# A change to a kernel

A Trainium2 kernel in raw Bass. Each change is traced through the code before it is run; then its result is given, and at the end why.

## The inputs

From the reference program:

~~~python
D_MODEL = 1024
BATCH = 1
SEQ = 256
DEPTH = 2
DEC_BATCH = 8
DEC_SEQ = 8
PAST_LEN = 2048
PAGE_SIZE = 128
MIX_W = D_MODEL
GROUP_W = MIX_W // 4
HEAD_DIM = 64
N_HEADS = GROUP_W // HEAD_DIM
RWKV_DECAY_RANK = 32
RWKV_ICL_RANK = 32
RWKV_GATE_RANK = 64
RWKV_GN_EPS = 64e-5
RWKV_COLS = 3 * GROUP_W + RWKV_DECAY_RANK + RWKV_ICL_RANK + RWKV_GATE_RANK
CONV_K = 4
RG_BLOCKS = N_HEADS
RG_BLOCK_W = GROUP_W // RG_BLOCKS
RG_C = 8.0
RG_COLS = 2 * GROUP_W
GDN_COLS = 4 * GROUP_W + 2 * N_HEADS
GLA_DK = HEAD_DIM // 2
GLA_GATE_RANK = 16
GLA_TAU = 16.0
GLA_COLS = 2 * N_HEADS * GLA_DK + 2 * GROUP_W + GLA_GATE_RANK
IN_COLS = RWKV_COLS + RG_COLS + GDN_COLS + GLA_COLS
D_FF = ((8 * D_MODEL // 3 + 127) // 128) * 128
CHUNK = 64
NORM_EPS = 1e-6
IN_SPLITS = [RWKV_COLS, RWKV_COLS + RG_COLS, RWKV_COLS + RG_COLS + GDN_COLS]
GDN_SPLITS = [3 * GROUP_W, 4 * GROUP_W, 4 * GROUP_W + N_HEADS]
kernel_name = 'hybrid_rwkv7_rglru_gdn_gla_macaron_step'
F32 = jnp.float32
~~~

The reference program's inputs, by name, type and shape:

~~~text
x_prompt: float32 [1, 256, 1024]
x_sample: float32 [8, 8, 1024]
state_rwkv_shift: float32 [2, 8, 896]
state_rwkv_wkv: float32 [2, 8, 4, 64, 64]
state_rglru_conv: float32 [2, 8, 3, 256]
state_rglru_h: float32 [2, 8, 256]
state_gdn_conv: float32 [2, 8, 3, 768]
state_gdn_S: float32 [2, 8, 4, 64, 64]
state_gla_S: float32 [2, 8, 4, 32, 64]
norm_ffn1: float32 [2, 1024]
ffn1_gate: float32 [2, 1024, 2816]
ffn1_up: float32 [2, 1024, 2816]
ffn1_down: float32 [2, 2816, 1024]
norm_mix: float32 [2, 1024]
w_in: float32 [2, 1024, 3224]
w_out: float32 [2, 1024, 1024]
rwkv_mu: float32 [2, 896]
rwkv_w0: float32 [2, 256]
rwkv_w2: float32 [2, 32, 256]
rwkv_a0: float32 [2, 256]
rwkv_a2: float32 [2, 32, 256]
rwkv_g2: float32 [2, 64, 256]
rwkv_k_k: float32 [2, 256]
rwkv_k_a: float32 [2, 256]
rwkv_r_k: float32 [2, 4, 64]
rwkv_ln_w: float32 [2, 256]
rwkv_ln_b: float32 [2, 256]
rg_conv_w: float32 [2, 4, 256]
rg_conv_b: float32 [2, 256]
rg_wa: float32 [2, 4, 64, 64]
rg_ba: float32 [2, 256]
rg_wx: float32 [2, 4, 64, 64]
rg_bx: float32 [2, 256]
rg_lambda: float32 [2, 256]
gdn_conv_w: float32 [2, 4, 768]
gdn_A_log: float32 [2, 4]
gdn_dt_bias: float32 [2, 4]
gdn_norm_w: float32 [2, 64]
gla_g2: float32 [2, 16, 128]
gla_gb: float32 [2, 128]
gla_norm_w: float32 [2, 64]
norm_ffn2: float32 [2, 1024]
ffn2_gate: float32 [2, 1024, 2816]
ffn2_up: float32 [2, 1024, 2816]
ffn2_down: float32 [2, 2816, 1024]
norm_final: float32 [1024]
~~~

## The kernel

This version passes the check below. Parts that the changes do not touch are left out, as marked.

~~~python
from contextlib import ExitStack
import numpy as np
import concourse.bass as bass
from concourse import mybir
F32, F32R, U32 = mybir.dt.float32, mybir.dt.float32r, mybir.dt.uint32
ACT = mybir.ActivationFunctionType
ALU = mybir.AluOpType
D, DEPTH, SEQ, DECB, DECT = 1024, 2, 256, 8, 8
TOK = SEQ + DECB * DECT
GW, HD, NH, DK = 256, 64, 4, 32
CH = 64
NC = TOK // CH
DEC = NC - 1
FF = 2816
KT, FT = D // 128, FF // 128
# ... lines 16 to 20 left out
RING = 4
FFN_UNITS = 3 * FT
IN_TILES = 26
IN0 = FFN_UNITS
OUT0 = IN0 + IN_TILES
FFN2 = OUT0 + KT
UNITS = FFN2 + FFN_UNITS
# ... lines 28 to 31 left out
T_RW, T_SMALL, T_GDN, T_GLA, T_RG, T_Z, T_GT, T_RGG = 0, 3, 8, 14, 18, 20, 22, 24
# ... lines 33 to 37 left out
LATE = 14
def raw_places():
    place, nth, last = [], [], []
    held = {}
# ... lines 42 to 51 stand in the diff
        mine.append(u)
# ... lines 53 to 56 left out
    at, out = 0, {}
# ... lines 58 to 70 left out
SIN, SINN = columns([("shift", 7 * 8), ("rgc", 2 * 8 * 3), ("h", 2 * 8), ("gc", 6 * 8 * 3)])
SOUT, SOUTN = columns([("shift", 7 * 9), ("rgc", 2 * 9 * 3), ("h", 2 * 9), ("gc", 6 * 9 * 3)])
MST, MSTN = columns([("rw", 2 * NSEQ * 64), ("gdn", 2 * NSEQ * 64), ("gla", NSEQ * 64)])
# ... lines 74 to 96 stand in the diff
    def upto(self, layer, k=None):
        return layer * self.n + (self.n if k is None else k)
# ... lines 99 to 101 left out
class Stage:
    def __init__(self, whole, at):
        self.sem, self.whole, self.at = whole.sem, whole, at
    def upto(self, layer, k=None):
        return self.whole.upto(layer, self.at)
# ... lines 107 to 111 left out
        self.eng, self.own, self.layer, self.last, self.wait = eng, own, layer, None, wait
    def __call__(self, ins, sig=None):
# ... lines 114 to 117 left out
    def settle(self):
        self.wait(self.eng, *self.last)
def program(nc, xT, wts, par, cst, sin, mst, yT, sout, mout):
    with ExitStack() as ctx:
# ... lines 122 to 139 left out
        chain = sb("chain", [128, 2 * 4 * 128 + 4 * 64])
# ... lines 141 to 147 left out
        ar = sb("ar", [128, 80 * TOK])
        ps = ctx.enter_context(nc.psum_tensor("ps", [128, 8, 512], F32))
        def A(u, n, pat=None, **kw):
            v = ar[:, u * TOK:u * TOK + n]
            return v.rearrange(pat, **kw) if pat else v
        def P(name, i=0, n=1):
            return pr[:, PAR[name][0] + i:PAR[name][0] + i + n]
# ... lines 155 to 157 left out
        PT = "q (p t) -> q p t"
        CP = "q (c p t) -> q c p t"
        rw_g, rw_bonus, rP = (A(u, 640, PT, p=2) for u in (0, 2, 4))
        kkr = A(6, 1280, "q (c p k t) -> q c p k t", c=NC, p=2, k=2)
        BE = A(10, 1280, "q (c p k t) -> q c p k t", c=NC, p=2, k=2)
        CD = A(14, 1280, "q (c p k t) -> q c p k t", c=NC, p=2, k=2)
        rVt, kLt, bLt = (A(u, 640, CP, c=NC, p=2) for u in (18, 20, 22))
        gz, eG, kbe, qe = (A(u, 640, PT, p=2) for u in (24, 26, 28, 30))
        KQ = A(32, 1280, "q (c p k t) -> q c p k t", c=NC, p=2, k=2)
        bvt, gkdt = (A(u, 640, CP, c=NC, p=2) for u in (36, 38))
# ... lines 168 to 171 left out
        rgg = A(50, 640, PT, p=2)
# ... lines 173 to 186 stand in the diff
        lqe = A(74, 320)
        lVt = A(75, 640, CP, c=NC, p=2)
        lkt = A(77, 320, "q (c p t) -> q c p t", c=NC, p=2)
# ... lines 190 to 200 stand in the diff
        UM = {g: A(u, 1024, "q (p s v) -> q p s v", p=2, s=DECB) for g, u in ((0, 10), (1, 14))}
# ... lines 202 to 205 left out
        dec_out = [v[:, 0:256].rearrange("q (k p t) -> q k p t", k=2, p=2) for v in (rstd, A(72, 256))]
# ... lines 207 to 210 left out
        Mrw, Mgdn = mstate("rw"), mstate("gdn")
        Mgla = mstate("gla", 1)[:, 0]
        chain_of = [chain[:, 512 * i:512 * i + 512].rearrange("q (c p v) -> q c p v", c=4, p=2) for i in range(2)]
        chain_l = chain[:, 1024:1280].rearrange("q (c v) -> q c v", c=4)
# ... lines 215 to 217 left out
        tri = C("tri").rearrange("q (d k t) -> q d k t", d=2, k=2)
        lev = C("lev").rearrange("q (l t) -> q l t", l=7)
        sel = P("glag", 0, 256).rearrange("q (p m) -> q p m", p=2)
        wrg = [P("wa", 0, 128).rearrange("q (p m) -> q p m", p=2), P("wx", 0, 128).rearrange("q (p m) -> q p m", p=2)]
        half = [slice(0, 64), slice(64, 128)]
        I64 = [lev[half[b], 0, :] for b in range(2)]
        def seqs(v, pad, first=0, n=DECT):
            at = (pad + SEQ) if pad else SEQ
            flat = v[..., at:at + DECB * (DECT + pad)]
            if len(v.shape) == 2:
                return flat.rearrange("q (s t) -> q s t", s=DECB)[:, :, first:first + n]
            return flat.rearrange("q p (s t) -> q p s t", s=DECB)[:, :, :, first:first + n]
        def chunked(v):
            return v.rearrange("q p (c t) -> q c p t", c=NC)
# ... lines 232 to 241 left out
        def banks(bank, runs, w=64):
            lo, hi = runs
            flat = ps[:, bank:bank + 3, :].rearrange("q b t -> q (b t)") if bank <= 5 else \
                ps[:, bank:8, :].rearrange("q b t -> q (b t)")
            return flat[:, lo * w:hi * w].rearrange("q (u t) -> q u t", u=hi - lo)
        DEC_BANK = (6, 4, 3)
        OUT_NTH = {2: 1, 0: 2, 1: 3}
        def blocks(level):
            return 10 if level <= 2 else 8
# ... lines 251 to 255 left out
        hi_ready, lo_ready = signal("hi_ready", UNITS), signal("lo_ready", UNITS)
        unit_used = signal("unit_used", UNITS)
        v_step, a_step, g_step = signal("v_step", V_STEPS), signal("a_step", A_STEPS), signal("g_step", G_STEPS)
# ... lines 259 to 263 left out
        S = {}
# ... lines 265 to 272 left out
        def apart(eng, s, value):
            eng.wait_ge(s.sem, value).then_inc(passed.sem, 1)
        def plain(eng, s, value):
            eng.wait_ge(s.sem, value)
        def on(eng, layer, s, k=None):
            s = S[s] if isinstance(s, str) else s
            apart(eng, s, s.upto(layer, k)) if eng.engine in OWN_WAITS else eng.wait_ge(s.sem, s.upto(layer, k))
# ... lines 280 to 287 left out
        def _(sp):
            def load(unit, i=0):
                s = RAW_PLACE[unit]
                sp.dma_start(raw[:, s, :], wts[bass.ds(i * RING + unit, 1), :, :].rearrange("n p c -> (n p) c")) \
                    .then_inc(raw_in[s].sem, 16)
            def load_x(s):
                sp.dma_start(x[:, 2 * s:2 * s + 2, :], xT[:, 2 * s:2 * s + 2, :]).then_inc(x_in[s].sem, 16)
            def one(unit):
                sp.wait_ge(lo_ready.sem, RAW_LAST[unit] + 1)
                load(unit)
            def stream(first, end):
                with sp.Fori(0, (end - first) // RING) as i:
                    for u in range(first, first + RING):
                        sp.wait_ge(lo_ready.sem, i * RING + u - RING + 1)
                        load(u, i)
                for u in range(first + (end - first) // RING * RING, end):
                    sp.wait_ge(lo_ready.sem, u - RING + 1)
# ... lines 305 to 312 left out
            sp.dma_start(cs[:], cst).then_inc(const_in.sem, 16)
            done = RING
# ... lines 315 to 332 stand in the diff
                sp.dma_start(yT[:, 2 * s:2 * s + 2, :], x[:, 2 * s:2 * s + 2, :]).then_inc(y_out.sem, 16)
            sp.wait_ge(y_out.sem, 64)
        @block.tensor
        def _(pe):
            def put(ins, name):
                ins.then_inc(S[name].sem, 1)
                S[name].one_more()
# ... lines 340 to 345 left out
            def tile_mm(layer, n, bank, i=0):
                pe.wait_ge(lo_ready.sem, layer * UNITS + i * RING + n + 1)
# ... lines 348 to 411 left out
            def cht(v, c, p, b):
                return v[half[b], p, c * CH:(c + 1) * CH]
# ... lines 414 to 450 left out
            def to_rows(src, bank, name):
                def f(c, p, b):
                    u = c * 2 + p
                    return pe.matmul(ps[half[b], bank + u // 8, (u % 8) * 64:(u % 8) * 64 + 64], cht(src, c, p, b), I64[b],
                                     start=True, stop=True)
# ... lines 456 to 465 stand in the diff
# ... lines 466 to 532 left out
            def rg_gate(layer, g):
# ... lines 534 to 541 left out
                put(ins, "rg_mm")
# ... lines 543 to 555 stand in the diff
                for m in range(blocks(l)):
# ... lines 557 to 572 left out
            def recurrences(layer):
# ... lines 574 to 580 stand in the diff
                            on(pe, layer, "R0T", g + 1)
# ... lines 582 to 584 left out
                        for p in range(2):
# ... lines 586 to 598 stand in the diff
# ... lines 599 to 605 left out
                    for g in range(2):
                        on(pe, layer, ("rU", "gU")[g], c + 1)
                        for p in range(2):
# ... lines 609 to 616 stand in the diff
# ... lines 617 to 625 left out
            def gla_within(layer):
                for c in range(NC):
                    for p in range(2):
                        for b in range(2):
# ... lines 630 to 636 stand in the diff
                            pe.matmul(ps[half[b], 4 + p, c * CH:(c + 1) * CH], chain_l[r, c, :], lqe[r, c * CH:(c + 1) * CH],
# ... lines 638 to 648 left out
            def output(layer, g):
                on(pe, layer, ("rU", "gU")[g])
                on(pe, layer, ("rM", "gM")[g])
# ... lines 652 to 658 stand in the diff
                            terms.append(lambda b: (rVt[half[b], c, p, :], CD[half[b], c, p, 1, :]))
# ... lines 660 to 768 left out
        def _(act):
# ... lines 770 to 812 left out
            for layer in range(DEPTH):
                st = Steps(act, a_step, layer, plain)
                def say(ins, name):
                    return st(ins, S[name])
# ... lines 817 to 835 left out
                def ahead(*ms):
                    for m in ms:
                        split_hi(layer, IN0 + RING + m)
# ... lines 839 to 844 stand in the diff
                ahead(1, 2)
                act.preload_act_table_set("sigmoid_and_others")
                act.wait_ge(S["xm"].sem, S["xm"].upto(layer, 1))
# ... lines 848 to 850 left out
                act.wait_ge(in_read.sem, in_read.upto(layer, T_SMALL + 1))
                say(act.activation(small[0:NH, :], small[0:NH, :], ACT.Sigmoid), "beta")
                act.wait_ge(S["kkraw"].sem, S["kkraw"].upto(layer))
# ... lines 854 to 875 left out
                act.wait_ge(S["kk_sum"].sem, S["kk_sum"].upto(layer))
# ... lines 877 to 885 left out
                act.wait_ge(S["gla_ab"].sem, S["gla_ab"].upto(layer))
                st(act.activation(ltm, ltm, ACT.Exp, scale=-1.0))
                st.settle()
                say(act.activation(lnt[R, :], lnt[R, :], ACT.Ln, bias=C("one")[R]), "sp_dt")
# ... lines 890 to 895 stand in the diff
                st(act.activation(kLt[:].rearrange("q c p t -> q (c p) t"), banks(4, (0, 10)), ACT.Copy))
# ... lines 897 to 900 left out
                act.wait_ge(S["Gb_mm"].sem, S["Gb_mm"].upto(layer))
# ... lines 902 to 906 left out
                act.wait_ge(S["conv"].sem, S["conv"].upto(layer, 4))
# ... lines 908 to 913 left out
                act.wait_ge(S["conv"].sem, S["conv"].upto(layer))
# ... lines 915 to 917 left out
                act.wait_ge(S["Gdiff"].sem, S["Gdiff"].upto(layer))
# ... lines 919 to 922 left out
                act.wait_ge(S["gdn_sum"].sem, S["gdn_sum"].upto(layer))
                for k in range(4):
                    st(act.activation(gsq[:, k, :], ps[:, 4 + k, 0:TOK], ACT.Ln, bias=C("e12")))
                st.settle()
                say(act.activation(gsq[:], gsq[:], ACT.Exp, scale=-0.5), "gdn_rn")
                ahead(16, 17)
                inverse_t(0, 4)
                act.wait_ge(S["gq"].sem, S["gq"].upto(layer))
                say(act.activation(kq[:, :, :, 1, :], chunked(cq[:, 0:2, :]), ACT.Copy), "kq_q")
                ahead(18, 19, 20)
                inverse_t(0, 5)
                ahead(21)
                on(act, layer, "gdn_rows_mm", 1)
# ... lines 936 to 942 stand in the diff
# ... lines 943 to 967 left out
                act.wait_ge(S["rg_y"].sem, S["rg_y"].upto(layer))
# ... lines 969 to 976 left out
                for c in range(NC):
# ... lines 978 to 984 stand in the diff
# ... lines 985 to 987 left out
                    elif c == 3:
                        act.wait_ge(S["rg_b2"].sem, S["rg_b2"].upto(layer))
                        say(act.activation(rgb[:], rgt[:], ACT.Sqrt), "rg_b")
                def take_out(g):
                    on(act, layer, "out_mm", OUT_NTH[g])
                    say(act.activation(yo[g][:], ps[:, 2 * g:2 * g + 2, 0:TOK], ACT.Copy), "yo")
# ... lines 994 to 1000 stand in the diff
                on(act, layer, "o_ready", 1)
# ... lines 1002 to 1019 left out
                for name in ("shift_kept", "gc_kept", "rgc_kept", "rg_kept"):
# ... lines 1021 to 1026 stand in the diff
                norm_split(layer, 2, "n2")
# ... lines 1028 to 1032 left out
            for n, k in enumerate((KT - 1, *range(KT - 1))):
                act.wait_ge(x_new.sem, DEPTH * 24 - KT + n + 1)
                act.activation(nsq[:, k, :], x[:, k, :], ACT.Square).then_inc(sq_ready.sem, 1)
            act.wait_ge(sum_mm.sem, DEPTH * 3 + 1)
            act.activation(lnt[:], ps[:, 7, 0:TOK], ACT.Ln, bias=C("e6"), scale=1.0 / D).then_inc(a_step.sem, 1)
            act.wait_ge(a_step.sem, DEPTH * A_STEPS + 1)
            act.activation(rstd[:], lnt[:], ACT.Exp, scale=-0.5).then_inc(rstd_ready.sem, 1)
            act.wait_ge(state_out.sem, DEPTH * 32)
        @block.vector
        def _(ve):
# ... lines 1043 to 1081 left out
            for layer in range(DEPTH):
                st = Steps(ve, v_step, layer, plain)
                def say(ins, name):
                    return st(ins, S[name])
# ... lines 1086 to 1104 left out
                def ahead(*ms):
                    for m in ms:
                        split_lo(layer, IN0 + RING + m)
                def rw_mix(lo, hi):
# ... lines 1109 to 1113 left out
                    for k in range(lo, hi):
                        st(stt(xm[:, k, 0:SEQ], xm[:, k, 0:SEQ], P("mu", k), rwp[:, k, 1:1 + SEQ], ALU.mult, ALU.add))
                        say(stt(seqs(xm[:, k, :], 0), seqs(xm[:, k, :], 0), P("mu", k), seqs(rwp[:, k, :], 1, 1), ALU.mult, ALU.add), "xm")
# ... lines 1117 to 1123 stand in the diff
                    st.settle()
# ... lines 1125 to 1138 left out
                def rw_scaled():
                    on(ve, layer, "kk_rn")
                    st(tt(kk[:], kk[:], rsq[:], ALU.mult))
                    st.settle()
# ... lines 1143 to 1148 stand in the diff
                def rw_gain():
                    ve.wait_ge(S["rk_sum"].sem, S["rk_sum"].upto(layer))
# ... lines 1151 to 1196 left out
                def gdn_decays():
                    on(ve, layer, "Gc_mm")
                    say(ve.tensor_copy(Gc, ps[:, 4, 0:10].rearrange("q (c p) -> q c p", c=NC)), "Gc")
# ... lines 1200 to 1207 stand in the diff
                def gdn_keys():
# ... lines 1209 to 1211 left out
                def gdn_scaled():
                    ve.wait_ge(S["bb_mm"].sem, S["bb_mm"].upto(layer))
# ... lines 1214 to 1220 stand in the diff
                    on(ve, layer, "kq")
# ... lines 1222 to 1224 left out
                    on(ve, layer, "eGd")
# ... lines 1226 to 1237 stand in the diff
                def gla_decay():
                    ve.wait_ge(S["gla_ln"].sem, S["gla_ln"].upto(layer))
# ... lines 1240 to 1264 left out
                def gla_last():
# ... lines 1266 to 1268 left out
                    st(tt(lqe, gla[:, 0, :], lB, ALU.mult))
# ... lines 1270 to 1281 stand in the diff
                    on(ve, layer, "KQ_mm")
# ... lines 1283 to 1300 left out
                def rg_scan():
# ... lines 1302 to 1315 left out
                    ve.wait_ge(S["rg_h"].sem, S["rg_h"].upto(layer))
# ... lines 1317 to 1322 left out
                def turn(g, n):
                    st.settle()
# ... lines 1325 to 1356 stand in the diff
                            rg_root()
# ... lines 1358 to 1380 left out
                def gated(g):
# ... lines 1382 to 1385 left out
                    else:
                        gate = gz if g == 1 else gt
# ... lines 1388 to 1394 stand in the diff
                        v = M[:, :, 1:, :].rearrange("q p s v -> q p (s v)")
# ... lines 1396 to 1491 left out
# ... lines 1492 to 1498 stand in the diff
# ... lines 1499 to 1516 left out
# ... lines 1517 to 1523 stand in the diff
# ... lines 1524 to 1547 left out
        def _(gp):
            for layer in range(DEPTH):
                st = Steps(gp, g_step, layer, apart)
                def say(ins, name):
                    return st(ins, S[name])
# ... lines 1553 to 1570 left out
                def edge(buf, pad, name, dims):
                    st(gp.memset(buf[:, :, 0:pad], 0.0))
                    src = si[:, SIN[name][0]:SIN[name][0] + SIN[name][1]].rearrange("q (k s t) -> q k s t", k=dims, s=DECB)
# ... lines 1574 to 1594 stand in the diff
                    on(gp, layer, "lE", l)
# ... lines 1596 to 1648 stand in the diff
                            ins = gp.tensor_tensor(v, v, d_, ALU.mult)
                            say(ins, "dec_decay") if p else st(ins)
                    else:
                        on(gp, layer, "leB")
                        on(gp, layer, "out_mm", OUT_NTH[2])
# ... lines 1654 to 1661 stand in the diff
                say(gp.tensor_copy(ho[:, :, 1:], seqs(ri, 0, DECT - 1, 1).rearrange("q p s t -> q p (s t)")), "rg_kept")
                sm = C("seqm").unsqueeze(2).broadcast_to([128, DECB, 64])
                for g in range(3):
# ... lines 1665 to 1673 left out
                    for j, (dst, src) in enumerate(srcs):
# ... lines 1675 to 1680 stand in the diff
# ... lines 1681 to 1689 left out
def constants(norm_final):
    c = np.zeros((128, CSTN), np.float32)
    def put(name, a):
        at, n = CST[name]
        c[:, at:at + n] = np.asarray(a, np.float32).reshape(-1, n)
# ... lines 1695 to 1701 left out
    lev = [s == t]
# ... lines 1703 to 1711 left out
    at, n = CST["nf"]
# ... lines 1713 to 1730 left out
        for m, at in enumerate(TILE_COL):
# ... lines 1732 to 1734 left out
        for at, src, n in ((0, b0, NH), (32, b0 + NH, NH), (64, GLA_GD, 16)):
# ... lines 1736 to 1739 left out
    def put(name, a):
        at, n = PAR[name]
        par[:, :, at:at + n] = a.reshape(L, 128, n)
# ... lines 1743 to 1756 left out
        at = PAR["glag"][0] + 64 * h
# ... lines 1758 to 1769 left out
        at, n = MST[name]
# ... lines 1771 to 1780 left out
        at, w = SOUT[name]
# ... lines 1782 to 1784 left out
        at, w = MST[name]
        p = w // NSEQ // 64
        return mo[:, :, at:at + w].reshape(L, 128, p, NSEQ, 64).transpose(0, 3, 2, 1, 4).reshape(L, NSEQ, NH, dk, 64)
    st = [small_of("shift", 7, 1), matrix_of("rw", 64).transpose(0, 1, 2, 4, 3), small_of("rgc", 2, 3), small_of("h", 2, 1),
          small_of("gc", 6, 3), matrix_of("gdn", 64), matrix_of("gla", DK)]
# ... lines 1790 to 1800 left out
~~~

## The check

Each version is built for the chip and then run in the instruction-level simulator with its race detector on. The run must end, and the outputs must be finite and agree with the reference within bounds. A version can fail by a data race, a semaphore race, a deadlock, NaN or inf, wrong values, a read of memory that it has not written, or a refusal by the build. The simulator fills memory that was never written with NaN and refuses most reads of bytes that still belong to an earlier tile.

## Change 1, to the kernel above

~~~diff
--- before.py
+++ after.py
@@ -42,10 +42,10 @@
     for u in range(DEPTH * UNITS):
         n = u % UNITS
         s = u % RING
-        if IN0 + LATE <= n < IN0 + IN_TILES:
+        if IN0 + LATE <= n < OUT0 + 6:
             s = (n - IN0) % 2
-        elif OUT0 <= n < OUT0 + RING:
-            s = (0, 1, 3, 3)[n - OUT0]
+        elif OUT0 + 6 <= n < OUT0 + KT:
+            s = n - OUT0 - 4
         mine = held.setdefault(s, [])
         place.append(s)
         last.append(mine[-1] if mine else -1)
@@ -74,23 +74,23 @@
 RWP = 1 + SEQ + DECB * (1 + DECT)
 CVP = 3 + SEQ + DECB * (3 + DECT)
 MIX_SIGNALS = {
-    "padded": ("pads", "chain_zero", "rg_pads"), "xm": 7, "lora_in": 1, "lora_mm": 3, "sg": 2, "ra": 2,
+    "padded": ("pads", "rg_pads"), "xm": 7, "lora_in": 1, "lora_mm": 3, "sg": 2, "ra": 2,
     "rw_gc": 2, "shift_kept": 1, "kkraw": 2, "kk_sq": 1, "rkr": 2, "head_sums": ("kk_sum", "rk_sum", "gdn_sum"), "cum": 2, "prev": 1,
-    "rw_P": 1, "kk_rn": 1, "rb": 1, "rw_ops": 1, "kPi": 1, "bPi": 1, "bonus": 1, "kbL": 4,
+    "rw_P": 1, "kk_rn": 1, "rb": 1, "rw_ops": 1, "kPi": 1, "bPi": 1, "bonus": 1,
     "rw_pairs": 2, "rw_pairs_read": 6,
     "rw_rows_mm": 3, "rw_rows": 1, "conv": 6, "gdn_act": ("beta", "sp_dt", "cqk", "gsq", "cq", "gdn_rn"),
     "gates": 1, "gcum": 1, "gdn_spread": ("Gb_mm", "Gc_mm", "bb_mm"), "Gb": 2, "eG": 1,
-    "gdn_keys": ("Gc", "Gdiff", "Glast", "gq", "kq", "vb", "kd"), "kq_q": 1, "E": 1, "eGd": 1, "EM": 4, "KQ_mm": 1, "KQ": 3, "gdn_rows_mm": 2, "gdn_rows": 1, "gc_kept": 1,
+    "gdn_keys": ("Gc", "Gdiff", "Glast", "gq", "kq0", "kq", "vb", "kd"), "kq_q": 1, "E": 1, "eGd": 1, "KQ_mm": 1, "KQ": 3, "gdn_rows_mm": 2, "gdn_rows": 1, "gc_kept": 1,
     "gla_z": 1, "gla_log": ("gla_ab", "gla_ln"), "gla_min": 1, "At_zero": 1, "lD": 6, "lE": 6, "lqs": 6,
     "lks": 6, "gla_lev": 7, "gla_take": 14, "lBl": 1, "leB": 1, "lkd": 1, "gla_rows_mm": 2, "gla_rows": 1,
     "xc": 2, "rg_mm": 2, "rg_gates": 4, "sp_lam": 1, "rg_y": 2, "rg_a": 1, "rg_b2": 1, "rg_b": 1, "rg_h": 2,
-    "rg_kept": 1, "rgc_kept": 1, "lS_mm": 1, "lS": 4, "o_ready": 4, "o_hi": 4, "o_lo": 4, "LB0": 6, "LB1": 6, "inv_mm0": 10, "inv_mm1": 10, "XY0": 11, "XY1": 11, "T0": 5, "T1": 5,
-    "R0_mm": 2, "R0T": 2, "rR_mm": 5, "gR_mm": 5, "rR": 5,
+    "rg_kept": 1, "rgc_kept": 1, "lS_mm": 1, "lS": 4, "o_ready": 4, "o_hi": 4, "o_lo": 4, "eye0": 1, "eye1": 1, "inv_mm0": 10, "inv_mm1": 10, "XY0": 11, "XY1": 11, "T0": 5, "T1": 5,
+    "R0_mm": 2, "R0T": 2, "rR_mm": 5, "gR_mm": 4, "rR": 5,
     "gR": 5, "rU_mm": 5, "gU_mm": 5, "rU": 5, "gU": 5, "rM_mm": 4, "gM_mm": 4, "rM": 8, "gM": 8, "out_mm": 3,
     "yo": 3, "yo_dec": 3, "ysq0": 1, "ysq1": 1, "ysq2": 1, "yrs": 2, "mean_mm": 1, "mean_read": 1, "var_mm": 3, "VM": 6, "dec_mm": 3,
     "dec_decay": 3, "var_read": 2, "dec_add": 3, "sq_sum": 3,
 }
-V_STEPS, A_STEPS, G_STEPS = 121, 32, 16 + 3 * 6
+V_STEPS, A_STEPS, G_STEPS = 123, 32, 12 + 3 * 6
 class Signal:
     def __init__(self, ctx, nc, name, n=1):
         self.sem, self.n, self.given, self.name = ctx.enter_context(nc.semaphore(name)), n, 0, name
@@ -173,14 +173,13 @@
         rwp = A(52, 7 * RWP, PT, p=7)
         xm = A(60, 7 * TOK, PT, p=7)
         sg, cum, Pinv = (A(u, 640, PT, p=2) for u in (67, 69, 71))
-        Pprev, kmod, bPi, kPi, bL, kL, kk = (A(u, 640, PT, p=2) for u in (26, 28, 30, 32, 34, 36, 38))
+        Pprev, kmod, bPi, kPi, kk = (A(u, 640, PT, p=2) for u in (26, 28, 30, 32, 38))
         ra, rsq, rtm = (A(u, 640, PT, p=2) for u in (47, 49, 40))
         gcp = A(73, 6 * CVP, PT, p=6)
         cq = A(52, 6 * TOK, PT, p=6)
         gsq = A(60, 4 * TOK, PT, p=4)
         Gb, Gd, kd, vb = (A(u, 640, PT, p=2) for u in (67, 71, 60, 77))
         E = A(69, 640, CP, c=NC, p=2)
-        EM = KQ
         kq = A(73, 1280, "q (c p k t) -> q c p k t", c=NC, p=2, k=2)
         Gc = tiny[:, 0:10].rearrange("q (c p) -> q c p", c=NC)
         At = A(68, 640, "q (p c t) -> q p c t", p=2, c=NC)
@@ -190,11 +189,13 @@
         lE, lkd, ltm, lmin = (A(u, 320) for u in (66, 79, 24, 25))
         lB = lnt[:]
         lqs, lks = [A(62, 320), A(63, 320)], [A(64, 320), A(65, 320)]
-        xc, rr, ri, rga, rgb, rgt = (A(u, 640, PT, p=2) for u in (52, 54, 56, 58, 52, 47))
+        xc, rr, ri, rga, rgb, rgt = (A(u, 640, PT, p=2) for u in (52, 54, 56, 70, 52, 47))
         slots = raw[:].rearrange("q s c -> q (s c)")
-        Y, X, Tm = ([slots[:, at:at + 640].rearrange("q (m s) -> q m s", m=10) for at in ats]
-                    for ats in ((2048, 1408), (2688, 768), (3328, 128)))
-        LB = [A(u, 640, "q (m s) -> q m s", m=10) for u in (58, 70)]
+        Y, X, Tm = ([v.rearrange("q (m s) -> q m s", m=10) for v in vs]
+                    for vs in ((slots[:, 2048:2688], A(58, 640)), (slots[:, 2688:3328], chain[:, 0:640]),
+                               (slots[:, 3328:3968], chain[:, 640:1280])))
+        low = [v[:].rearrange("q c p k t -> q (c p) k t")[:, :, 0, :] for v in (BE, KQ)]
+        bar = A(56, 128, "q (d t) -> q d t", d=2)
         RR = [A(u, 640, CP, c=NC, p=2) for u in (60, 64)]
         UU = [A(u, 640, CP, c=NC, p=2) for u in (62, 66)]
         VM = {g: A(u, 1024, "q (p s v) -> q p s v", p=2, s=DECB) for g, u in ((0, 6), (2, 52))}
@@ -315,18 +316,13 @@
             for layer in range(DEPTH):
                 late = layer * UNITS + IN0 + LATE
                 stream(done, late)
-                held = layer * UNITS + OUT0 + 2
+                held = layer * UNITS + OUT0 + 6
                 for u in range(late, held):
                     one(u)
-                apart(sp, S["XY0"], S["XY0"].upto(layer))
-                one(held)
-                one(held + 1)
                 apart(sp, S["rU_mm"], S["rU_mm"].upto(layer))
-                apart(sp, S["gU_mm"], S["gU_mm"].upto(layer))
+                for u in range(held, held + 2 + RING):
+                    one(u)
                 done = held + 2 + RING
-                sp.wait_ge(lo_ready.sem, held + 2)
-                for u in range(held + 2, done):
-                    load(u)
             stream(done, DEPTH * UNITS)
             for s in range(4):
                 sp.wait_ge(x_new.sem, DEPTH * 24 + 2 * s + 2)
@@ -456,10 +452,9 @@
                 put(each(f), name)
             def rw_rows(layer):
                 on(pe, layer, "rw_pairs_read")
-                on(pe, layer, "kbL")
                 to_rows(xm[:, 4:6], 2, "rw_rows_mm")
-                to_rows(kL, 4, "rw_rows_mm")
-                to_rows(bL, 6, "rw_rows_mm")
+                to_rows(kPi, 4, "rw_rows_mm")
+                to_rows(bPi, 6, "rw_rows_mm")
             def gdn_sums(layer):
                 on(pe, layer, "gsq")
                 on(pe, layer, "Gc")
@@ -543,13 +538,12 @@
             def inverse_unit(g, m, b):
                 return ps[half[b], 2 * (1 - g) + m // 8, (m % 8) * 64:(m % 8) * 64 + 64]
             def inverse_t(layer, g, l):
-                on(pe, layer, f"LB{g}", l + 1)
                 on(pe, layer, f"XY{g}", 2 * l)
                 if l == 1:
                     on(pe, layer, *(("rw_rows",) if g == 0 else (in_read,)))
                 for m in range(blocks(l)):
                     for b in range(2):
-                        ins = pe.matmul(inverse_unit(g, m, b), LB[g][half[b], m], X[g][half[b], m], start=True, stop=True)
+                        ins = pe.matmul(inverse_unit(g, m, b), low[g][half[b], m], X[g][half[b], m], start=True, stop=True)
                 put(ins, f"inv_mm{g}")
             def inverse_y(layer, g, l):
                 on(pe, layer, f"T{g}", l)
@@ -574,7 +568,6 @@
                 on(pe, layer, "XY0")
                 on(pe, layer, "XY1")
                 on(pe, layer, "gla_rows")
-                on(pe, layer, "chain_zero")
                 for c in range(NC):
                     for g in range(2):
                         if c == DEC:
@@ -586,13 +579,21 @@
                             for b in range(2):
                                 o = ps[half[b], g, p * 64:p * 64 + 64]
                                 if c == DEC:
-                                    a_, r_ = dec_out[g][half[b], 0, p, :], I64[b]
-                                else:
-                                    a_, r_ = (kkr[half[b], c, p, 0, :] if g == 0 else cht(kbe, c, p, b)), chain_of[g][half[b], c, p, :]
-                                ins = pe.matmul(o, a_, r_, start=True, stop=(g == 1))
+                                    ins = pe.matmul(o, dec_out[g][half[b], 0, p, :], I64[b], start=True, stop=(g == 1))
+                                elif c:
+                                    a_ = kkr[half[b], c, p, 0, :] if g == 0 else cht(kbe, c, p, b)
+                                    ins = pe.matmul(o, a_, chain_of[g][half[b], c, p, :], start=True, stop=(g == 1))
                                 if g == 0:
-                                    ins = pe.matmul(o, CD[half[b], c, p, 0, :], rVt[half[b], c, p, :], start=False, stop=True)
-                        put(ins, ("rR_mm", "gR_mm")[g])
+                                    ins = pe.matmul(o, CD[half[b], c, p, 0, :], rVt[half[b], c, p, :], start=(c == 0), stop=True)
+                        if c or g == 0:
+                            put(ins, ("rR_mm", "gR_mm")[g])
+                    if c < DEC:
+                        for p in range(2):
+                            for b in range(2):
+                                o = ps[half[b], 6, p * 64:p * 64 + 64]
+                                pe.matmul(o, kLt[half[b], c, p, :], rVt[half[b], c, p, :], start=(p == 0), stop=False, skip_group_check=True)
+                                if c:
+                                    pe.matmul(o, I64[b], chain_of[0][half[b], c, p, :], start=False, stop=False, skip_group_check=True)
                     for g in range(2):
                         on(pe, layer, ("rR", "gR")[g], c + 1)
                         for p in range(2):
@@ -609,8 +610,8 @@
                             for b in range(2):
                                 o = ps[half[b], 6 + g, p * 64:p * 64 + 64]
                                 if g == 0:
-                                    pe.matmul(o, kLt[half[b], c, p, :], rVt[half[b], c, p, :], start=True, stop=False)
-                                    ins = pe.matmul(o, bLt[half[b], c, p, :], UU[0][half[b], c, p, :], start=False, stop=True)
+                                    ins = pe.matmul(o, bLt[half[b], c, p, :], UU[0][half[b], c, p, :], start=False, stop=True,
+                                                    skip_group_check=True)
                                 else:
                                     ins = pe.matmul(o, gkdt[half[b], c, p, :], UU[1][half[b], c, p, :], start=True, stop=True)
                         put(ins, ("rM_mm", "gM_mm")[g])
@@ -630,7 +631,7 @@
                             pe.matmul(ps[half[b], 4 + p, c * CH:(c + 1) * CH], lVt[half[b], c, p, :], At[half[b], p, c, :],
                                       start=(c == 0), stop=(c == DEC), skip_group_check=True)
             def gla_between(layer):
-                for c in range(DEC):
+                for c in range(1, DEC):
                     for p in range(2):
                         for b in range(2):
                             r = slice(DK * (2 * p + b), DK * (2 * p + b) + DK)
@@ -652,7 +653,7 @@
                 for c in range(NC):
                     for p in range(2):
                         terms = []
-                        if c < DEC:
+                        if 0 < c < DEC:
                             terms.append(lambda b: (chain_of[g][half[b], c, p, :],
                                                     kkr[half[b], c, p, 1, :] if g == 0 else cht(qe, c, p, b)))
                         if g == 0:
@@ -839,6 +840,10 @@
                 def inverse_t(g, l):
                     on(act, layer, f"inv_mm{g}", 2 * l - 1)
                     say(act.activation(Tm[g][:, 0:blocks(l), :], banks(2 * (1 - g), (0, blocks(l))), ACT.Copy), f"T{g}")
+                def eye(g):
+                    if g == 0:
+                        act.wait_ge(lo_ready.sem, layer * UNITS + IN0 + LATE)
+                    say(act.activation(Y[g], lev[:, 0, :].unsqueeze(1).broadcast_to([128, 10, CH]), ACT.Copy), f"eye{g}")
                 def decode_out(g):
                     on(act, layer, "R0_mm", g + 1)
                     say(act.activation(rstd[:, 0:256] if g == 0 else A(72, 256), ps[:, 6 + g, 0:256], ACT.Copy), "R0T")
@@ -890,6 +895,7 @@
                 say(act.activation(tiny[:, 11:13], tiny[:, 11:13], ACT.Ln, bias=C("one")), "sp_lam")
                 say(act.activation(ltm, ltm, ACT.Ln, bias=C("one")), "gla_ln")
                 ahead(7, 8, 9)
+                eye(0)
                 on(act, layer, "rw_rows_mm", 1)
                 st(act.activation(rVt[:].rearrange("q c p t -> q (c p) t"), banks(2, (0, 10)), ACT.Copy))
                 on(act, layer, "rw_rows_mm", 2)
@@ -936,7 +942,9 @@
                 st(act.activation(bvt[:].rearrange("q c p t -> q (c p) t"), banks(4, (0, 10)), ACT.Copy))
                 on(act, layer, "gdn_rows_mm", 2)
                 say(act.activation(gkdt[:].rearrange("q c p t -> q (c p) t"), banks(6, (0, 10)), ACT.Copy), "gdn_rows")
-                ahead(22, 23)
+                ahead(22)
+                eye(1)
+                ahead(23, 24, 25)
                 def gla_scale(l):
                     n = TOK if l <= 3 else SEQ
                     on(act, layer, "lD", l)
@@ -978,7 +986,13 @@
                     on(act, layer, "rR_mm", c + 1)
                     say(act.activation(RR[0][:, c], ps[:, 0, 0:128].rearrange("q (p t) -> q p t", p=2), ACT.Copy), "rR")
                     on(act, layer, "rU_mm", c + 1)
-                    say(act.activation(UU[0][:, c], ps[:, 2, 0:128].rearrange("q (p t) -> q p t", p=2), ACT.Copy, scale=-1.0), "rU")
+                    say(act.activation(UU[0][:, c], ps[:, 2, 0:128].rearrange("q (p t) -> q p t", p=2), ACT.Copy), "rU")
+                    if c < DEC:
+                        on(act, layer, "rM_mm", c + 1)
+                        t_ = c * CH + CH - 1
+                        for p in range(2):
+                            dst = chain_of[0][:, c + 1, p, :] if c + 1 < DEC else Mrw[:, p, 0, :]
+                            say(act.activation(dst, ps[:, 6, p * 64:p * 64 + 64], ACT.Copy, scale=rP[:, p, t_:t_ + 1]), "rM")
                     if c == 0:
                         st(act.activation(gz[:], gz[:], ACT.Silu))
                     elif c == 1:
@@ -994,7 +1008,6 @@
                 def square(g):
                     say(act.activation(ysq[g][:], yo[g][:], ACT.Square), f"ysq{g}")
                 take_out(2)
-                ahead(24, 25)
                 on(act, layer, "yo_dec", OUT_NTH[2])
                 square(2)
                 take_out(0)
@@ -1021,6 +1034,7 @@
                     on(act, layer, name)
                 act.dma_start(sout[bass.ds(layer, 1), :, :].rearrange("a q n -> (a q) n"), so[:]).then_inc(state_out.sem, 16)
                 on(act, layer, "dec_add")
+                on(act, layer, "dec_decay")
                 for name in ("rM", "gM", "lS"):
                     on(act, layer, name)
                 act.dma_start(mout[bass.ds(layer, 1), :, :].rearrange("a q n -> (a q) n"), ms[:]).then_inc(state_out.sem, 16)
@@ -1117,7 +1131,7 @@
                     st.settle()
                 def rw_keys_raw():
                     for p in range(2):
-                        say(ts(kk[:, p, :], xm[:, 2 + p, :], P("kk", p), None, ALU.mult), "kkraw")
+                        say(ts(kk[:, p, :], xm[:, 2 + p, :], P("kk", p), -1.0, ALU.mult, ALU.mult), "kkraw")
                 def rw_keys():
                     st(ts(tiny[:, 13:15], P("ka", 0, 2), -1.0, 1.0, ALU.mult, ALU.add))
                     on(ve, layer, "ra")
@@ -1143,6 +1157,8 @@
                     say(tt(ra[:], kk[:], ra[:], ALU.mult), "rb")
                     on(ve, layer, "rw_P")
                     st(tt(kkr[:, :, :, 0, :], chunked(kk), chunked(Pprev), ALU.mult))
+                    on(ve, layer, "rb")
+                    say(stt(bPi[:], ra[:], -1.0, Pinv[:], ALU.mult, ALU.mult), "bPi")
                 def rw_rest():
                     say(tt(kkr[:, :, :, 1, :], chunked(xm[:, 0:2, :]), chunked(rP), ALU.mult), "rw_ops")
                     say(tt(kPi[:], kmod[:], Pinv[:], ALU.mult), "kPi")
@@ -1200,8 +1216,11 @@
                     on(ve, layer, "Gb")
                     on(ve, layer, "Gc")
                     st(tt(E[:], chunked(Gb), Gc.unsqueeze(3).broadcast_to([128, NC, 2, CH]), ALU.subtract))
-                    st.settle()
-                    say(ts(E[:], E[:], 0.0, None, ALU.min), "Gdiff")
+                    st(ts(bar, tri[:, :, 1, :], 1e30, -1e30, ALU.mult, ALU.add))
+                    st.settle()
+                    e_ = E[:].rearrange("q c p t -> q (c p) t")
+                    st(tt(e_[:, 0:8, :], e_[:, 0:8, :], bar[:, 0, :].unsqueeze(1).broadcast_to([128, 8, CH]), ALU.min))
+                    say(tt(e_[:, 8:10, :], e_[:, 8:10, :], bar[:, 1, :].unsqueeze(1).broadcast_to([128, 2, CH]), ALU.min), "Gdiff")
                     on(ve, layer, "bPi")
                     gl = list(last_minus(Gd, Gb, True))
                     st(gl[0]); say(gl[1], "Glast")
@@ -1214,7 +1233,9 @@
                     ve.wait_ge(S["cq"].sem, S["cq"].upto(layer))
                     st.settle()
                     on(ve, layer, "gc_kept")
-                    say(tt(kq[:, :, :, 0, :], chunked(cq[:, 2:4, :]), ps[:, 4:6, 0:TOK].rearrange("q p (c t) -> q c p t", c=NC), ALU.mult), "kq")
+                    for p in range(2):
+                        say(stt(kq[:, :, p, 0, :], cq[:, 2 + p, :].rearrange("q (c t) -> q c t", c=NC), -1.0,
+                                ps[:, 4 + p, 0:TOK].rearrange("q (c t) -> q c t", c=NC), ALU.mult, ALU.mult), ("kq0", "kq")[p])
                     say(tt(vb[:], cq[:, 4:6, :], ps[:, 4:6, 0:TOK], ALU.mult), "vb")
                 def gdn_reads():
                     on(ve, layer, "eG")
@@ -1226,12 +1247,12 @@
                     say(tt(kd[:], cq[:, 2:4, :], Gd[:], ALU.mult), "kd")
                 def gdn_pairs():
                     on(ve, layer, "KQ_mm")
-                    on(ve, layer, "EM")
+                    on(ve, layer, "E")
                     for j, bank in enumerate((5, 6, 7)):
                         n = 4 if j < 2 else 2
-                        say(tt(KQ[:, 2 * j:2 * j + n // 2].rearrange("q c p k t -> q (c p) (k t)"),
-                               ps[:, bank, 0:n * 128].rearrange("q (u t) -> q u t", u=n),
-                               EM[:, 2 * j:2 * j + n // 2].rearrange("q c p k t -> q (c p) (k t)"), ALU.mult), "KQ")
+                        e_ = E[:, 2 * j:2 * j + n // 2].rearrange("q c p t -> q (c p) t").unsqueeze(2).broadcast_to([128, n, 2, CH])
+                        say(tt(KQ[:, 2 * j:2 * j + n // 2].rearrange("q c p k t -> q (c p) k t"),
+                               ps[:, bank, 0:n * 128].rearrange("q (u k t) -> q u k t", u=n, k=2), e_, ALU.mult), "KQ")
                 def gla_floor():
                     ve.wait_ge(S["gla_ab"].sem, S["gla_ab"].upto(layer))
                     say(ts(lmin, ps[:, 6, 0:TOK], P("gb"), 0.0, ALU.add, ALU.min), "gla_min")
@@ -1270,12 +1291,14 @@
                     say(tt(lkd, gla[:, 1, :], lkd, ALU.mult), "lkd")
                 def gla_chain():
                     on(ve, layer, "lS_mm")
-                    on(ve, layer, "chain_zero")
                     ve.wait_ge(state_in.sem, layer * 32 + 32)
                     for c in range(DEC):
                         dst = chain_l[:, c + 1, :] if c + 1 < DEC else Mgla[:, 0, :]
-                        say(stt(dst, chain_l[:, c, :], lB[:, c * CH + CH - 1:c * CH + CH], ps[:, 5, c * 64:c * 64 + 64],
-                                ALU.mult, ALU.add), "lS")
+                        if c:
+                            say(stt(dst, chain_l[:, c, :], lB[:, c * CH + CH - 1:c * CH + CH], ps[:, 5, c * 64:c * 64 + 64],
+                                    ALU.mult, ALU.add), "lS")
+                        else:
+                            say(ve.tensor_copy(dst, ps[:, 5, 0:64]), "lS")
                         st.settle()
                 def rg_conv():
                     ve.wait_ge(S["rg_pads"].sem, S["rg_pads"].upto(layer))
@@ -1325,32 +1348,37 @@
                     say(ve.transpose(X[g][:, 0:n, :].rearrange("q m s -> q (m s)"), Y[g][:, 0:n, :].rearrange("q m s -> q (m s)")),
                         f"XY{g}")
                 def inverse(g, l):
-                    y_ = Y[g][:, 0:blocks(l), :]
+                    n = blocks(l)
+                    pick = lev[:, l + 1, :].bitcast(U32).unsqueeze(1).broadcast_to([128, n, CH])
                     if l == 0:
-                        on(ve, layer, f"LB{g}", 1)
-                        ve.wait_ge(lo_ready.sem, layer * UNITS + (IN0 + LATE if g == 0 else OUT0 + 2))
-                        eye = lev[:, 0, :].unsqueeze(1).broadcast_to([128, 10, CH])
-                        say(tt(y_, eye, LB[g][:], ALU.subtract), f"XY{g}")
+                        on(ve, layer, f"eye{g}")
+                        on(ve, layer, ("rw_pairs_read", "KQ")[g], 3)
+                        say(ve.copy_predicated(Y[g], pick, low[g]), f"XY{g}")
                     else:
                         on(ve, layer, f"inv_mm{g}", 2 * l)
-                        say(tt(y_, y_, banks(2 * (1 - g), (0, blocks(l))), ALU.subtract), f"XY{g}")
+                        say(ve.copy_predicated(Y[g][:, 0:n, :], pick, banks(2 * (1 - g), (0, n))), f"XY{g}")
                     if l < 5:
                         turn(g, blocks(l))
                 def recurrences():
                     for c in range(NC):
-                        on(ve, layer, "gR_mm", c + 1)
-                        say(tt(RR[1][:, c], bvt[:, c], ps[:, 1, 0:128].rearrange("q (p t) -> q p t", p=2), ALU.subtract), "gR")
+                        if c:
+                            on(ve, layer, "gR_mm", c)
+                            say(tt(RR[1][:, c], bvt[:, c], ps[:, 1, 0:128].rearrange("q (p t) -> q p t", p=2), ALU.add), "gR")
+                        else:
+                            on(ve, layer, "gdn_rows")
+                            say(ve.tensor_copy(RR[1][:, c], bvt[:, c]), "gR")
                         on(ve, layer, "gU_mm", c + 1)
                         say(ve.tensor_copy(UU[1][:, c], ps[:, 3, 0:128].rearrange("q (p t) -> q p t", p=2)), "gU")
                         if c == DEC:
                             break
                         t = c * CH + CH - 1
-                        for g, (M, D_) in enumerate(((Mrw, rP), (Mgdn, eG))):
-                            on(ve, layer, ("rM_mm", "gM_mm")[g], c + 1)
-                            for p in range(2):
-                                dst = chain_of[g][:, c + 1, p, :] if c + 1 < DEC else M[:, p, 0, :]
-                                say(stt(dst, chain_of[g][:, c, p, :], D_[:, p, t:t + 1], ps[:, 6 + g, p * 64:p * 64 + 64], ALU.mult, ALU.add),
-                                    ("rM", "gM")[g])
+                        on(ve, layer, "gM_mm", c + 1)
+                        for p in range(2):
+                            dst = chain_of[1][:, c + 1, p, :] if c + 1 < DEC else Mgdn[:, p, 0, :]
+                            if c:
+                                say(stt(dst, chain_of[1][:, c, p, :], eG[:, p, t:t + 1], ps[:, 7, p * 64:p * 64 + 64], ALU.mult, ALU.add), "gM")
+                            else:
+                                say(ve.tensor_copy(dst, ps[:, 7, p * 64:p * 64 + 64]), "gM")
                         if c == 0:
                             gla_chain()
                         elif c == 1:
@@ -1388,7 +1416,8 @@
                         st(stt(gate[:], yo[g][:], P("gnw" if g == 1 else "glw"), gate[:], ALU.mult, ALU.mult))
                 def dec_add(g):
                     on(ve, layer, "dec_mm", g + 1)
-                    on(ve, layer, "dec_decay", g + 1)
+                    if g:
+                        on(ve, layer, "dec_decay", g)
                     b0 = DEC_BANK[g]
                     if g < 2:
                         M = (Mrw, Mgdn)[g]
@@ -1492,7 +1521,9 @@
                 ahead(23)
                 inverse(1, 0)
                 evac(24)
+                ahead(24)
                 evac(25)
+                ahead(25)
                 gla_scale(1)
                 take(0)
                 gla_scale(2)
@@ -1517,7 +1548,6 @@
                 recurrences()
                 rg_out()
                 add_dec(2)
-                ahead(24, 25)
                 rw_shift()
                 gated(2)
                 add_dec(0)
@@ -1574,21 +1604,9 @@
                     return gp.tensor_copy(seqs(buf, pad, 0, pad), src)
                 st(edge(gcp, 3, "gc", 6))
                 say(edge(rwp, 1, "shift", 7), "pads")
-                say(gp.memset(chain[:], 0.0), "chain_zero")
                 on(gp, layer, in_read, 8)
                 say(kept(rwp, 1, "shift", 7), "shift_kept")
-                on(gp, layer, "rb")
-                on(gp, layer, "rw_P")
-                say(gp.tensor_tensor(bPi[:], ra[:], Pinv[:], ALU.mult), "bPi")
-                st.settle()
-                on(gp, layer, "kPi")
-                for dst, src in ((kL, kPi), (bL, bPi)):
-                    for p in range(2):
-                        pe_ = rP[:, p, 0:SEQ].rearrange("q (c t) -> q c t", c=DEC)[:, :, CH - 1:CH].broadcast_to([128, DEC, CH])
-                        st(gp.tensor_tensor(dst[:, p, 0:SEQ].rearrange("q (c t) -> q c t", c=DEC),
-                                            src[:, p, 0:SEQ].rearrange("q (c t) -> q c t", c=DEC), pe_, ALU.mult))
-                        de_ = seqs(rP[:, p, :], 0)[:, :, DECT - 1:DECT].broadcast_to([128, DECB, DECT])
-                        say(gp.tensor_tensor(seqs(dst[:, p, :], 0), seqs(src[:, p, :], 0), de_, ALU.mult), "kbL")
+                on(gp, layer, "bPi")
                 say(edge(rgp, 3, "rgc", 2), "rg_pads")
                 def gla_keys(l):
                     n = TOK if l <= 3 else SEQ
@@ -1596,53 +1614,26 @@
                     if l >= 3:
                         on(gp, layer, "gla_lev", l - 1)
                     say(gp.tensor_tensor(lks[l % 2][:, 0:n], gla[:, 1, 0:n], lE[:, 0:n], ALU.mult), "lks")
-                def blocks_below(g, l):
-                    nu = blocks(l)
-                    m_ = lev[:, l + 1, :].unsqueeze(1).broadcast_to([128, nu, CH])
-                    if l == 1:
-                        on(gp, layer, f"XY{g}", 1)
-                    elif l > 1:
-                        on(gp, layer, f"inv_mm{g}", 2 * l - 3)
-                    s_ = (BE, KQ)[g][:].rearrange("q c p k t -> q (c p) k t")[:, 0:nu, 0, :]
-                    say(gp.tensor_tensor(LB[g][:, 0:nu, :], s_, m_, ALU.mult), f"LB{g}")
-                on(gp, layer, "rw_pairs_read", 3)
-                blocks_below(0, 0)
-                blocks_below(0, 1)
-                blocks_below(0, 2)
                 on(gp, layer, in_read, T_GDN + 6)
                 say(kept(gcp, 3, "gc", 6), "gc_kept")
-                blocks_below(0, 3)
-                on(gp, layer, "E")
-                on(gp, layer, "rw_rows_mm", 3)
-                for k, (lo, n) in enumerate(((0, 8), (8, 2))):
-                    for j in range(2):
-                        e_ = E[:].rearrange("q c p t -> q (c p) t")[:, lo:lo + n, :]
-                        m_ = tri[:, k, j, :].unsqueeze(1).broadcast_to([128, n, CH])
-                        say(gp.tensor_tensor(EM[:].rearrange("q c p k t -> q (c p) k t")[:, lo:lo + n, j, :], e_, m_, ALU.mult), "EM")
-                st.settle()
+                on(gp, layer, "KQ")
                 on(gp, layer, "Glast")
                 say(gp.memset(At[:], 0.0), "At_zero")
-                blocks_below(0, 4)
-                blocks_below(0, 5)
-                on(gp, layer, "KQ")
                 on(gp, layer, "kd")
-                blocks_below(1, 0)
-                blocks_below(1, 1)
                 gla_keys(1)
                 gla_keys(2)
-                blocks_below(1, 2)
                 gla_keys(3)
-                blocks_below(1, 3)
                 gla_keys(4)
                 gla_keys(5)
-                blocks_below(1, 4)
                 gla_keys(6)
                 on(gp, layer, "xc")
                 say(kept(rgp, 3, "rgc", 2), "rgc_kept")
-                blocks_below(1, 5)
                 def decay(g):
                     if g < 2:
-                        on(gp, layer, "R0_mm", g + 1)
+                        if g == 0:
+                            on(gp, layer, "dec_add", 1)
+                        else:
+                            on(gp, layer, "R0_mm", 2)
                         for p in range(2):
                             v = (Mrw, Mgdn)[g][:, p, 1:, :]
                             d_ = seqs((rP, eG)[g][:, p, :], 0)[:, :, DECT - 1:DECT].broadcast_to([128, DECB, 64])
@@ -1654,8 +1645,8 @@
                         v = Mgla[:, 1:, :]
                         d_ = seqs(lB, 0)[:, :, DECT - 1:DECT].broadcast_to([128, DECB, 64])
                         say(gp.tensor_tensor(v, v, d_, ALU.mult), "dec_decay")
-                for g in range(3):
-                    decay(g)
+                decay(1)
+                decay(2)
                 on(gp, layer, "rg_h")
                 ho = so[:, SOUT["h"][0]:SOUT["h"][0] + 18].rearrange("q (p s) -> q p s", p=2)
                 st(gp.tensor_copy(ho[:, :, 0], ri[:, :, SEQ - 1]))
@@ -1675,6 +1666,7 @@
                         for p in range(2):
                             ins = gp.tensor_tensor(dst[:, p], src[:, DEC, p, :].unsqueeze(1).broadcast_to([128, DECB, 64]), sm, ALU.mult)
                             say(ins, "VM") if j == len(srcs) - 1 else st(ins)
+                decay(0)
                 add_squares(2)
                 apart(gp, state_out, layer * 32 + 32)
         for s in [v_step, a_step, g_step, in_read] + [s.whole if isinstance(s, Stage) else s for s in S.values()]:
~~~

### Trace

1. Hunks, in order.
- Ring places: late units use raw slots 0 and 1 until `OUT0 + 6`; the last two output units use slots 2 and 3.
- Signals: `chain_zero`, `kbL`, `EM`, `LB*` go; `eye0/1` and `kq0` come; `gR_mm` 5→4; V steps 121→123; G steps 16→12 (+18).
- Arena: `bL`, `kL`, `EM`, `LB` go; `rga` moves 58→70; Y/X/Tm of g=1 move to `A(58)` and `chain`; `low` and `bar = A(56,128)` are new.
- sp: output loads rescheduled.
- PE: row turns from `kPi`/`bPi`; inverse from `low`; c=0 chain terms dropped; bank 6 accumulates early.
- Act: `eye`, positive `rU`, `rM` taken over, `ahead` moved, `dec_decay` wait.
- VectorE: negated keys, `bPi`, min with `bar`, `copy_predicated`, first-trip copies.
- GpSimd: `kL`/`bL`, EM and LB products removed; `decay(0)` last.

2. Do the counters agree? Unnamed `st(...)` calls appear to be what the step constants count. GpSimd loses 2·2 = 4 of them: 16→12. VectorE's `Gdiff` section goes from one unnamed step to three: 121→123. `eye` is named, so A stays 32. `gR_mm` is put for c=1..4, four times, and VectorE waits for `c`. `rM` is still 4·2 = 8. The `kq0, kq, vb, kd` stages follow their issue order. Consistent.

3. Slots. Units IN0+14..OUT0+5 alternate 0/1; OUT0+6 and OUT0+7 take 2 and 3. Y0, X0, Tm0 are columns 2048..3967, inside slots 2 and 3. `apart(sp, S["rU_mm"], ...upto(layer))` precedes the load of OUT0+6, and `rU_mm` at c=4 is the last read of Y0. For FFN2, layer 0 starts at unit 100 (100%4=0) and layer 1 at 266 (266%4=2); `one(u)` waits on `RAW_LAST`, so both phases are covered. `done` = OUT0+12 in both old and new code.

4. Can `eye(0)` overwrite undigested weights? It waits for `lo_ready` ≥ layer·UNITS+80, meaning units up to 79 are split. Act has itself issued `ahead(9)` = IN0+13 = 79 just before. VectorE must reach its own `ahead(9)` without an Act result from after `eye(0)`. Those calls are left out, so that deadlock is neither shown nor excluded.

5. Signs. `kkraw` is multiplied by -1, so kk and `rb` are negative; `bPi` multiplies by -1 again and is positive, as before. kkr[0] is negative, hence BE and CD[0] are negated; R is negated; `rU` without `scale=-1.0` gives the old U. For GDN, kq[0] is negative, so kbe and KQ[0] are; `bvt + ...` replaces `bvt - ...`. Decode R0 uses the same negated operands. The signs match.

6. Inverse. The old form was I − masked L, then Y −= Y·L·Y. The new one copies −L, or the negated product, at mask `lev[l+1]`. X and Y are block diagonal, so the off-diagonal block of the product involves only the L block there; an unmasked `low` with a diagonal changes only unpicked places. Levels 0..2 use 10 blocks, 3..5 use 8; `lev` index reaches 6 of 7. The mask is a 4-byte U32 view. A narrower PSUM write does not occur. Data, one source in PSUM, is legal on VectorE.

7. `bar` = tri·1e30 − 1e30 is 0 or −1e30; min with E gives a finite value whose exp is 0. KQ's k=0 rows now keep the diagonal, harmless by step 6. Where does `bar` live? Unit 56 is also `cq[:,4]` and part of `rwp`. The question is whether conv result 4 already stands there when `gdn_decays` runs. Act waits for all conv before `Gdiff`, which leaves either order on VectorE possible. The conv target and the calls are left out, so no fault can be shown. The Gdiff section does settle before reading `bar`.

8. Rows. PE reads `kPi` (32,33) and `bPi` (30,31) after `rw_pairs_read`; the pairs already needed both. Later writers: KQ waits on `KQ_mm`. qe (30,31) waits on `eG`, from Act; its `rw_rows_mm` 3 read would come before that, though those lines are left out.

9. Chain memory. X1 is chain 0..639, Tm1 640..1279. `chain_of[0][1]` is first written by Act after `rM_mm` 1, and the chain slices by VectorE after `gM_mm` 1 or later; PE has passed its inverse matmuls by then. With no zero fill, c=0 must be unread: PE's state terms need `elif c`/`if c`, `gla_between` starts at 1, `output` has `0 < c`, and `gM` and `lS` copy at c=0. Each read is closed.

10. Bank 6. At c=0: p=0 starts (clearing the bits of its half's quadrants), p=1 does not start and overwrites clear bits, then `bLt` adds. Halves are different quadrants. At c=1 the identity adds chain 1; scaling by rP at the chunk's last token gives P(S+KᵀV+BᵀU), equal to the old kL/bL form. The next trip needs Act's `rM` read complete; chain 1 needs it too.

11. The c=0 write to bank 6 now precedes `rR` and `rU`. Earlier readers include the R0 copy on Act (banks 6, 7) and perhaps the GLA takes. Printed waits before it are XY0, XY1 and `gla_rows`. Act's place for `decode_out` and the take banks are left out; this is the riskiest ordering, unresolved.

12. VectorE writes RR[1] chunk 0 (unit 64, formerly lks) after only `gdn_rows`. Its own preceding takes follow the `gla_lev` results, which would retire PE's lks reads; the last take is unprinted. `rga` at 70,71 overlays E and Gd, both consumed by `KQ` and `kd` well before the gates.

13. Decode. rw must now be added first, then decayed: `decay(0)` waits `dec_add` 1. Decays 1 and 2 give counts 1 and 2, matching `dec_decay, g`. Act waits for all three before the `mout` DMA and `norm_split(2)`, protecting ms and rP. GpSimd's `decay(0)` precedes `add_squares(2)`, which serves the later norm, so no cycle is visible.

14. Weighing: algebra, counts, slots and the unwritten chain all close. What stays open is `bar`'s overlay, the `eye(0)` wait, and bank 6 at c=0. The riskiest access that does close is the chain read without zero fill, closed by `elif c` and `0 < c < DEC`. A pass is forecast; should it fail, an unordered bank 6 write is the likeliest cause.

Verdict before the run: it passes the check (chance of passing: 66 in 100).

### Result

The version failed with a data race.

~~~text
RaceCondition: Single-core race (core 0)
WRITE(ar) without proper synchronization with prior op WRITE(ar) which is Activation instruction #207, but this WRITE is only synchronized with Activation instructions through #206.
Prior Instruction I-6853 : ACT Activation wait:S[conv]>=6 out=[dt.float32@ar_set+17920:[[25600, 128], [1, 640]]] in=[dt.float32@ar_set+17920:[[25600, 128], [1, 640]], 0, 1, 0] func=ActivationFunctionType.Silu  update:S[gdn_act]++1
Current Instruction I-8258 : DVE TensorScalarPtr out=[dt.float32@ar_set+17920:[[25600, 128], [1, 128]]] in=[dt.float32@cs_set+320:[[1300, 128], [128, 2], [1, 64]], 1000000000000000000000000000000, -1000000000000000000000000000000] op0=AluOpType.mult reverse0=False op1=AluOpType.add reverse1=False apply_transpose=False is_tensor_scalar_addr=False is_scalar_tensor_tensor=False is_tensor_tensor_scan=False negate_second_output=False  update:S[v_step]++1
~~~

## Trying a fix

The prior write is a Silu on Act, instruction #207, in place over 640 columns at ar offset 17920 after `conv` reaches 6. Since 17920 = 56 * 320, these are units 56 and 57, `cq[:, 4:6]`. The current write is VectorE's `ts(bar, ...)` over 128 columns at the same offset, synchronised with Act only through #206. The added `bar = A(56, 128, ...)` sets this off. Step 7 left this overlay open. A wait alone would not cure it: bar written after the Silu destroys values that `vb` still reads, and written before it destroys the conv result. The table needs separate memory until both minima have read it. Unit 34 lost its tenant `bL`, and `KQ` reaches it only in `gdn_pairs`, later on VectorE itself; `kPi` ends at unit 33.

~~~diff
--- before.py
+++ after.py
@@ -196,5 +196,5 @@
                                (slots[:, 3328:3968], chain[:, 640:1280])))
         low = [v[:].rearrange("q c p k t -> q (c p) k t")[:, :, 0, :] for v in (BE, KQ)]
-        bar = A(56, 128, "q (d t) -> q d t", d=2)
+        bar = A(34, 128, "q (d t) -> q d t", d=2)
         RR = [A(u, 640, CP, c=NC, p=2) for u in (60, 64)]
         UU = [A(u, 640, CP, c=NC, p=2) for u in (62, 66)]
~~~

The mask no longer overlaps `cq`, and the wait on `Gc` puts earlier PE reads of `KQ` behind the write. The minima follow a settle, while `KQ` is written only after `KQ_mm`; no step count or space total changes, since only an offset inside `ar` does. A left-out user of unit 34 is unlikely, because `bL` and then `EM` held it before. The greater risk is a hidden second fault: PE's early bank 6 write at chunk 0 against Act's decode copy, whose place is left out. Chance of passing: 72 in 100.

The patched version failed with a data race.

~~~text
RaceCondition: Single-core race (core 0)
WRITE(ar) without proper synchronization with prior op READ(ar) which is Pool instruction #28, but this WRITE is only synchronized with Pool instructions through #25.
Prior Instruction I-9647 :  PL TensorCopy out=[dt.float32@so_set+135:[[297, 128], [27, 6], [1, 3]]] in=[dt.float32@ar_set+23616:[[25600, 128], [347, 6], [1, 3]]]  update:S[g_step]++1
Current Instruction I-6880 : ACT Activation wait:S[gdn_keys]>=4 out=[dt.float32@ar_set+23424:[[25600, 128], [128, 10], [1, 64]]] in=[dt.float32@ar_set+16640:[[25600, 128], [64, 5], [320, 2], [1, 64]], 0, 1, 0] func=ActivationFunctionType.Copy  update:S[kq_q]++1
~~~

### A second try, on top of the first

The first fault is gone and one it hid now shows. Pool #28 is the `gc_kept` copy, reading `gcp` at offset 23616. Act's `kq_q` copy writes units 73 to 76 from 23424; its wait, `gdn_keys>=4`, is stage `gq`, and Act knows Pool only through #25. VectorE waits for `gc_kept` only before `kq`, a later stage. Formerly Pool ran `blocks_below(0, 3)` after that copy, PE waited for `LB0`, and Act's `inverse_t(0, 4)` waited for PE. Dropping `LB0` cut this path, so Act needs its own wait. Any Act wait before the write would do; this place delays nothing earlier. The same kind of borrowed order ends at bank 6: chunk 0's early write no longer follows Act's `rU`, hence likely not the `R0T` copy either, so it gets a wait.

~~~diff
--- before.py
+++ after.py
@@ -588,4 +588,6 @@
                         if c or g == 0:
                             put(ins, ("rR_mm", "gR_mm")[g])
+                    if c == 0:
+                        on(pe, layer, "R0T", 1)
                     if c < DEC:
                         for p in range(2):
@@ -935,4 +937,5 @@
                 inverse_t(0, 4)
                 act.wait_ge(S["gq"].sem, S["gq"].upto(layer))
+                on(act, layer, "gc_kept")
                 say(act.activation(kq[:, :, :, 1, :], chunked(cq[:, 0:2, :]), ACT.Copy), "kq_q")
                 ahead(18, 19, 20)
~~~

Pool reaches `gc_kept` after `bPi` and the input tiles, none of which needs `kq_q`, so the first wait closes the race without a cycle. The second orders the bank 6 write after the decode copy; it could deadlock only if that copy stood after Act's first `rR`, which the original bank 6 order makes unlikely. No step count changes. Another order once borrowed through `LB1` or `chain_zero` may still be missing among left-out lines. Chance of passing: 64 in 100.

The patched version passed the check.

The pass confirms that both reported races are gone; the patched version was not run on a chip. Unit 34 and the `gc_kept` wait cure them and undo no part of the change. By the printed names, units 36 and 37, given up by `kL`, would also hold `bar`. The `R0T` wait was a guess at left-out lines. No message called for it, so it may be more order than needed. In the first forecast, "the wait on `Gc`" is not the wait on PE: that is `on(ve, layer, "Gc_mm")`, and it puts those reads before the write. In the second, "Any Act wait before the write would do" is too wide: Pool reaches `gc_kept` only after `bPi`, and `bPi` needs Act's `kk_rn`, so a wait placed before Act gives `kk_rn` would deadlock.

## Why change 1 failed

Two rules decide the case. Scratch needs bytes that no live value holds, because a wait orders two writes and still lets one destroy the other; the race report gives the missing order and the shared bytes, and the code shows that `vb` still reads them. Before the change there was nothing to protect: `Gdiff` took the minimum against the constant 0.0, with no table in memory.

The second rule is that a write needs a path of waits from every earlier read or write of its bytes on another engine. `kq` and `gcp` both start at unit 73, and that path had run through a signal made for the inverse.

The first fault would harm a chip too, since the shared bytes are needed in either order. The second could, since the engines are independent processors and nothing holds Act's write until Pool has read (not run).

The trace in hindsight. Step 7 found the overlay and stopped: "which leaves either order on VectorE possible". The printed lines of `gdn_decays` hold no wait on Act's `cq` stage, and the step did not follow `vb`, which reads those columns. The call order is not printed, so certainty was out of reach, but the risk deserved more weight than a forecast of a pass gives it.

Step 14 named an unordered bank 6 write as the likeliest cause of a failure; neither failing run reports one. Step 3 says that `done` is OUT0+12 in both versions. The old code had `held` = OUT0+2 and so `done` = OUT0+8; only the new one gives OUT0+12. That slip has no part in either failure.

No step visited the second race. The printed lines showed the risk, though not for certain, since Act's lines before `kq_q` are partly left out. Step 1 lists the removal of `LB*`, but no step asked which other buffers those signals had ordered. The waits for `gc_kept` that were left, VectorE's before `kq0` and Act's before the `sout` DMA, do not cover `kq_q`. The run of the first try reported this race once `bar` had moved, and the patched version passes with Act's own wait.

To carry over. When scratch moves into a shared arena, list every live name on those units, its writers on other engines and its later readers, and treat an overlap with a live value as a fault whatever the waits. Where the old value is dead, the overlap is a fault only if no path of waits or explicit drain covers it. When a helper's signals are deleted, check which unrelated buffer reuse they ordered through other engines.
